# A change to a kernel

A Trainium2 kernel in Tile. Each change is traced through the code before it is run; then its result is given, and at the end why.

## The inputs

From the reference program:

~~~python
D_MODEL = 1024
BATCH = 1
SEQ = 512
DEPTH = 1
MIX_WIDTH = D_MODEL
NSA_WIDTH = MIX_WIDTH // 2
NSA_HEAD_DIM = 64
NSA_HEADS = NSA_WIDTH // NSA_HEAD_DIM
NSA_KV_HEADS = 2
NSA_GROUP = NSA_HEADS // NSA_KV_HEADS
NSA_KV_WIDTH = NSA_KV_HEADS * NSA_HEAD_DIM
CMP_STRIDE = 16
CMP_BLOCK = 2 * CMP_STRIDE
CMP_HIDDEN = 4 * NSA_HEAD_DIM
SEL_BLOCK = 64
N_SELECT = 16
WINDOW = 512
Q_BLOCK = 128
FORCED_SCORE = 1.0e4
MLSTM_WIDTH = MIX_WIDTH - NSA_WIDTH
MLSTM_HEADS = 4
MLSTM_V_DIM = MLSTM_WIDTH // MLSTM_HEADS
MLSTM_QK_DIM = MLSTM_V_DIM // 2
MLSTM_QK_WIDTH = MLSTM_HEADS * MLSTM_QK_DIM
MLSTM_CHUNK = 64
CONV_WIDTH = 4
REL_BUCKETS = 32
REL_MAX_DISTANCE = 128
MEM_TOKENS = 256
XATTN_HEADS = 4
XATTN_HEAD_DIM = D_MODEL // XATTN_HEADS
D_FF = -(-8 * D_MODEL // (3 * 256)) * 256
NORM_EPS = 1e-6
NEG_INF = -1.0e30
IN_WIDTH = sum(IN_SIZES)
IN_OFFSETS = tuple(int(o) for o in np.cumsum(IN_SIZES)[:-1])
kernel_name = 'hymba_nsa_mlstm_hybrid_layer'
~~~

The reference program's inputs, by name, type and shape:

~~~text
x: float32 [1, 512, 1024]
mem: float32 [1, 256, 1024]
rel_bias: float32 [8, 32]
mix_norm_pre: float32 [1, 1024]
w_in: float32 [1, 1024, 2848]
cmp_pos_k: float32 [1, 32, 64]
cmp_pos_v: float32 [1, 32, 64]
cmp_w1_k: float32 [1, 2048, 256]
cmp_w2_k: float32 [1, 256, 64]
cmp_w1_v: float32 [1, 2048, 256]
cmp_w2_v: float32 [1, 256, 64]
conv_w: float32 [1, 4, 512]
conv_b: float32 [1, 512]
mlstm_gate_bias: float32 [1, 2, 4]
mlstm_norm: float32 [1, 512]
w_out: float32 [1, 1024, 1024]
mix_norm_post: float32 [1, 1024]
xattn_norm_pre: float32 [1, 1024]
mem_norm: float32 [1, 1024]
w_xq: float32 [1, 1024, 1024]
w_xkv: float32 [1, 1024, 2048]
w_xo: float32 [1, 1024, 1024]
xattn_norm_post: float32 [1, 1024]
ffn_norm_pre: float32 [1, 1024]
w_gate_up: float32 [1, 1024, 5632]
w_down: float32 [1, 2816, 1024]
ffn_norm_post: float32 [1, 1024]
~~~

## The kernel

This version passes the check below. Parts that the changes do not touch are left out, as marked.

~~~python
import math
from contextlib import ExitStack
import concourse.bass as bass
import concourse.tile as tile
from concourse import mybir
from concourse._compat import with_exitstack
F32 = mybir.dt.float32
F32R = mybir.dt.float32r
AF = mybir.ActivationFunctionType
OP = mybir.AluOpType
AX = mybir.AxisListType
P = 128
S = 512
D = 1024
NT = S // P
KT = D // P
HD = 64
NH = 8
M = 256
FF = 2816
EPS = 1e-6
BIG = 1.0e30
DBG = None
# ... lines 24 to 40 left out
def hybrid_layer(ctx, tc, a, out):
    nc = tc.nc
    ENT = ctx.enter_context
    cst = ENT(tc.tile_pool(name="cst", bufs=1))
    rp = ENT(tc.tile_pool(name="rp", bufs=2))
    wp = ENT(tc.tile_pool(name="wp", bufs=4))
    tp = ENT(tc.tile_pool(name="tp", bufs=4))
    sl = ENT(tc.tile_pool(name="sl", bufs=6))
    yp = ENT(tc.tile_pool(name="yp", bufs=16))
    gp = ENT(tc.tile_pool(name="gp", bufs=24))
    sm = ENT(tc.tile_pool(name="sm", bufs=1))
    dr = ENT(tc.tile_pool(name="dr", bufs=1, space=bass.MemoryType.DRAM))
    psum = tc.tile_pool(name="psA", bufs=1, space=bass.MemoryType.PSUM, reuse_waits="tile")
    ps = psum.__enter__()
    BUFS = {"sc": 3, "tr": 2, "pv": 1, "d": 2}
    POOLPRE = False
    XP = 400
    AP = 400
    MP = 400
    x, mem = a["x"][0], a["mem"][0]
    def dbg(name, ap):
        if DBG is not None:
            DBG(nc, name, ap)
    def bank(tag, name=None):
        return ps.tile([P, 512], F32, tag=tag, name=name or "bk_" + tag, bufs=BUFS[tag])
    def slot(shape, dt=F32, name="slot"):
        return sl.tile(shape, dt, tag="S", name=name)
    def gran(shape=(P, 512), dt=F32, name="gran"):
        return gp.tile(list(shape), dt, tag="G", name=name)
    def ygran(shape=(P, 512), dt=F32, name="y"):
        return yp.tile(list(shape), dt, tag="Y", name=name)
    def sgran(shape=(P, 512), dt=F32, name="s"):
        return gp.tile(list(shape), dt, tag="s", name=name, bufs=7)
    def w4(shape, dt=F32, name="w4"):
        return wp.tile(shape, dt, tag="W", name=name)
    def x4(shape, dt=F32, name="x4"):
        return tp.tile(shape, dt, tag="T", name=name)
    def rawt(shape, name="raw"):
        return rp.tile(shape, F32, tag="raw", name=name)
    def small(shape, name, bufs=2):
        return sm.tile(shape, F32, tag=name, name=name, bufs=bufs)
    def split(hi, lo, src, eng=None, scale=None):
        if scale is None:
            nc.scalar.activation(hi, src, AF.Copy)
            (eng or nc.vector).tensor_tensor(lo, src, hi.bitcast(F32), op=OP.subtract)
        else:
            nc.scalar.activation(hi, src, AF.Copy, scale=scale)
            nc.vector.scalar_tensor_tensor(lo, src, scale, hi.bitcast(F32), op0=OP.mult, op1=OP.subtract)
    def kview(w):
        return w.rearrange("(k p) c -> p k c", p=P)
    w_in = a["w_in"][0]
    wv = kview(w_in)
    cc = cst.tile([P, 257], F32, name="cc")
    nc.scalar.dma_start(cc[:, 0:128], a["consts"][:, 0:128])
    ident, cmask, rowmask = cc[:, 0:128], cc[:, 128:256], cc[:, 256:257]
    mhalf = cst.tile([P, 8], F32, name="mhalf")
    nc.vector.memset(mhalf, -0.5)
    def gain_bc(ap):
        g = [sgran(name="gain") for _ in range(2)]
        for n in range(2):
            nc.scalar.dma_start(g[n], ap[:, 512 * n:512 * n + 512].to_broadcast([P, 512]))
        return g
    class Big:
        def __init__(self, name="hT"):
            self.h = [slot([P, 4, 512], F32R, name=name + "h") for _ in range(2)]
            self.l = [slot([P, 4, 512], F32R, name=name + "l") for _ in range(2)]
        def hi(self, k, c0=0, c1=512):
            return self.h[k // 4][:, k % 4, c0:c1]
        def lo(self, k, c0=0, c1=512):
            return self.l[k // 4][:, k % 4, c0:c1]
        def store(self, g, c0, c1, src):
            split(self.h[g][:, :, c0:c1], self.l[g][:, :, c0:c1], src)
    class Fine:
        def __init__(self, name, n=512, take=None):
            self.name, self.n, self.t, self.take = name, n, {}, take or gran
        def get(self, k):
            if k not in self.t:
                if self.n == 512:
                    self.t[k] = tuple(self.take((P, 512), F32R, name=self.name + q) for q in "hl")
                else:
                    g = gran((P, 2, self.n), F32R, name=self.name)
                    self.t[k] = (g[:, 0, :], g[:, 1, :])
            return self.t[k]
        def hi(self, k, c0=0, c1=None):
            return self.get(k)[0][:, c0:c1 or self.n]
        def lo(self, k, c0=0, c1=None):
            return self.get(k)[1][:, c0:c1 or self.n]
    def rstd_of(ss, n, scale=None):
        e = small([P, n], "rs_e", 4)
        if scale is None:
            nc.vector.tensor_scalar(e, ss, EPS, None, op0=OP.add)
        else:
            nc.vector.tensor_scalar(e, ss, scale, EPS, op0=OP.mult, op1=OP.add)
        r = small([P, n], "rs_r", 4)
        nc.gpsimd.tensor_tensor(r, e, mhalf[:, 0:n], op=OP.pow)
        return r
    def prenorm(xi, i, gain, H, tag="tr"):
        ss = small([P, 1], "ss", 4)
        xn = x4([P, D], name="xn")
        nc.scalar.activation(xn, xi, AF.Square, scale=1.0 / 32.0, accum_out=ss)
        r = rstd_of(ss, 1)
        for g in range(2):
            c = slice(512 * g, 512 * g + 512)
            eng = nc.gpsimd if g == 1 and POOLPRE else nc.vector
            eng.scalar_tensor_tensor(xn[:, c], xi[:, c], r, gain[g], op0=OP.mult, op1=OP.mult)
            b = bank(tag, "bk_pn")
            for k in range(4):
                kk = 4 * g + k
                nc.tensor.transpose(b[:, 128 * k:128 * k + 128], xn[:, 128 * kk:128 * kk + 128], ident)
            b3 = b.rearrange("p (k t) -> p k t", k=4)
            H.store(g, 128 * i, 128 * i + 128, b3)
    def square_sum(ss, src, junk):
        nc.scalar.activation(junk, src, AF.Square, scale=1.0 / 32.0, accum_out=ss)
    def post_first(b, gain):
        t = gran(name="yo")
        ss = small([P, 1], "ss0", 4)
        square_sum(ss, b, t)
        nc.vector.tensor_scalar(ss, ss, EPS, None, op0=OP.add)
        nc.vector.tensor_tensor(t, b, gain[0], op=OP.mult)
        return t, ss
    def post_second(first, b, gain, xi, xo):
        t0, ss0 = first
        t1 = gran(name="yo")
        junk = x4([P, 512], name="pn")
        ss = small([P, 1], "ss1", 4)
        square_sum(ss, b, junk)
        nc.vector.tensor_tensor(t1, b, gain[1], op=OP.mult)
        e = small([P, 1], "rs_e", 4)
        nc.gpsimd.tensor_tensor(e, ss, ss0, op=OP.add)
        r = small([P, 1], "rs_r", 4)
        nc.gpsimd.tensor_tensor(r, e, mhalf[:, 0:1], op=OP.pow)
        for n, t in enumerate((t0, t1)):
            c = slice(512 * n, 512 * n + 512)
            nc.vector.scalar_tensor_tensor(xo[:, c], t, r, xi[:, c], op0=OP.mult, op1=OP.add)
    def mm3(o, wh, wl, xh, xl, start, stop):
        nc.tensor.matmul(o, lhsT=wl, rhs=xh, start=start, stop=False)
        nc.tensor.matmul(o, lhsT=wh, rhs=xl, start=False, stop=False)
        nc.tensor.matmul(o, lhsT=wh, rhs=xh, start=False, stop=stop)
    def dense_T(*args, **kw):
        for _ in dense_tiles(*args, **kw):
            pass
    def dense_tiles(w, c0, nt, X, evac, n=512, tag="d", eng=None):
        raw = rawt([P, KT, 128 * nt])
        if isinstance(c0, int):
            nc.sync.dma_start(raw, kview(w)[:, :, c0:c0 + 128 * nt])
        else:
            for j, c in enumerate(c0):
                nc.sync.dma_start(raw[:, :, 128 * j:128 * j + 128], kview(w)[:, :, c:c + 128])
        for j in range(nt):
            hi, lo = w4([P, KT, P], F32R, name="whi"), w4([P, KT, P], F32R, name="wlo")
            split(hi, lo, raw[:, :, 128 * j:128 * j + 128], eng)
            b = bank(tag, "bk_dT")
            for k in range(KT):
                mm3(b[:, 0:n], hi[:, k], lo[:, k], X.hi(k), X.lo(k), k == 0, k == KT - 1)
            evac(j, b)
            yield
    def dense_N(*args, **kw):
        for _ in dense_steps(*args, **kw):
            pass
    def dense_steps(w, c0, X, nt, evac, tag="d"):
        banks = [bank(tag, "bk_dN") for _ in range(nt)]
        for g in range(2):
            raw = rawt([P, 4, 512])
            nc.sync.dma_start(raw, kview(w)[:, 4 * g:4 * g + 4, c0:c0 + 512])
            for q in range(2):
                hi, lo = w4([P, 2, 512], F32R, name="whi"), w4([P, 2, 512], F32R, name="wlo")
                split(hi, lo, raw[:, 2 * q:2 * q + 2, :])
                if 2 * g + q:
# ... lines 209 to 213 left out
                        mm3(banks[i], X.hi(kk, *t), X.lo(kk, *t), hi[:, k], lo[:, k], kk == 0, kk == KT - 1)
        for i in range(nt):
            evac(i, banks[i])
    def hold(w, c0):
        W = []
        for g in range(2):
            raw = rawt([P, 4, 512])
            nc.sync.dma_start(raw, kview(w)[:, 4 * g:4 * g + 4, c0:c0 + 512])
            for k in range(4):
                W.append((gran((P, 512), F32R, name="whi"), gran((P, 512), F32R, name="wlo")))
                split(*W[-1], raw[:, k, :])
        return W
    def dense_R(W, X, nt, evac, tag="d"):
        for i in range(nt):
            b = bank(tag, "bk_dR")
            t = (128 * i, 128 * i + 128)
            for k in range(KT):
                mm3(b, X.hi(k, *t), X.lo(k, *t), *W[k], k == 0, k == KT - 1)
            evac(i, b)
    H = Big()
    g_row = sgran((1, 2, 256), name="g_row")
    g_row2 = sgran((1, 2, 256), name="g_row")
    ones = cst.tile([1, P], F32, name="ones")
    nc.vector.memset(ones, 1.0)
    g_in = []
    for n, g in enumerate((g_row, g_row2)):
        nc.scalar.dma_start(g.rearrange("o a b -> o (a b)"), a["mix_norm_pre"][:, 512 * n:512 * n + 512])
        b = bank("tr", "bk_g")
        nc.tensor.matmul(b, lhsT=ones, rhs=g.rearrange("o a b -> o (a b)"), start=True, stop=True)
        t = sgran(name="gain")
        nc.vector.tensor_copy(t, b)
        g_in.append(t)
    gb = cst.tile([P, 8], F32, name="gb")
    nc.scalar.dma_start(gb, a["mlstm_gate_bias"][0].rearrange("(o i) h -> o (i h)", o=1).to_broadcast([P, 8]))
    gt_all = cst.tile([P, NT, 24], F32, name="gt_all")
    gl = cst.tile([P, NT, 8], F32, name="gl")
    vst = [gran((P, 4, P), F32R, name="vst") for _ in range(NT)]
    mvx = []
    wa, wm = [], []
    xin = [None] * NT
    def load_x(i):
        if i % 2 == 0:
            xin[i] = slot([P, 2, D], name="xin")
            xin[i + 1] = xin[i][:, 1, :]
            xin[i] = xin[i][:, 0, :]
        nc.sync.dma_start(xin[i], x[128 * i:128 * i + 128, :])
    def load_a(g):
        raw = rawt([P, 4, 288])
        k = slice(4 * g, 4 * g + 4)
        nc.sync.dma_start(raw[:, :, 0:128], wv[:, k, 896:1024])
        nc.sync.dma_start(raw[:, :, 128:280], wv[:, k, 1152:1304])
        nc.sync.dma_start(raw[:, :, 280:288], wv[:, k, 2328:2336])
        for k in range(4):
            hi, lo = gran((P, 288), F32R, name="wah"), gran((P, 288), F32R, name="wal")
            split(hi, lo, raw[:, k, :])
            wa.append((hi, lo))
    def load_m(g):
        raw = rawt([P, 4, 512])
        nc.sync.dma_start(raw, wv[:, 4 * g:4 * g + 4, 1816:2328])
        for k in range(4):
            hi, lo = ygran((P, 512), F32R, name="wmh"), ygran((P, 512), F32R, name="wml")
            split(hi, lo, raw[:, k, :])
            wm.append((hi, lo))
    load_x(0)
    load_a(0)
# ... lines 279 to 286 left out
    rbT = cst.tile([33, NH], F32, name="rbT")
    nc.vector.memset(rbT, 1.0)
    with nc.allow_non_contiguous_dma(reason="256 numbers"):
        nc.scalar.dma_start(rbT[0:32, :], a["rel_bias"].rearrange("h b -> b h"))
    fb = w4([8, 384], name="fb")
# ... lines 292 to 294 left out
    fd = dr.tile([P, NH, 384], F32, name="fd")
# ... lines 296 to 299 left out
    def load_bias(h):
        nB[h] = ygran(name="nB")
        nc.sync.dma_start(nB[h][:, 256:512], bass.AP(tensor=fd.tensor, offset=fd.offset + 127 + 384 * h,
                                                       ap=[[NH * 384 - 1, P], [1, 256]]))
        nc.gpsimd.tensor_copy(nB[h][:, 0:256], nB[h][:, 256:257].to_broadcast([P, 256]))
    for i in range(NT):
        prenorm(xin[i], i, g_in, H)
    nc.scalar.dma_start(cc[:, 128:257], a["consts"][:, 128:257])
    for i in range(NT):
# ... lines 309 to 319 left out
        if i % 2 == 0:
            mvx.append(slot([P, 2, 4, 258], F32R, name="mvx"))
            nc.gpsimd.memset(mvx[-1][:, :, :, 256:258].bitcast(F32), 1.0)
        m = mvx[-1][:, i % 2]
        split(m[:, :, 0:128], m[:, :, 128:256], b.rearrange("p (h d) -> p h d", h=4))
# ... lines 325 to 332 left out
    nc.scalar.activation(e_, e_, AF.Exp, scale=-1.0)
    nc.vector.tensor_scalar(z_, e_, 2.0, None, op0=OP.add)
    nc.vector.reciprocal(z_, z_)
    nc.vector.tensor_tensor(z_, e_, z_, op=OP.mult)
    nc.vector.tensor_tensor(z2, z_, z_, op=OP.mult)
    nc.vector.tensor_scalar(p_, z2, 1.0 / 17.0, None, op0=OP.mult)
    for c in range(7, 0, -1):
        nc.vector.scalar_tensor_tensor(p_, p_, 1.0 / (2 * c + 1), z2, op0=OP.add, op1=OP.mult)
    nc.vector.scalar_tensor_tensor(p_, p_, 1.0, z_, op0=OP.add, op1=OP.mult)
    nc.vector.tensor_scalar(e_, f_, 0.0, None, op0=OP.min)
    nc.vector.scalar_tensor_tensor(f_, p_, -2.0, e_, op0=OP.mult, op1=OP.add)
    ir, lr, mr, br_ = (gran((4, 512), name="rows") for c in range(4))
    for c, dst in ((0, ir), (4, lr)):
        b = bank("tr", "bk_rows")
# ... lines 347 to 359 left out
    rd = dr.tile([4, 512], F32, name="rd")
# ... lines 361 to 364 left out
    ub = cst.tile([P, 14, 4], F32, name="ub")
    bu = bank("tr", "bk_bu")
    gap = small([4, NT, NT], "gap", 1)
    for j in range(NT):
        for i in range(j, NT):
# ... lines 370 to 372 left out
            if i > j:
                if i == j + 1:
                    nc.vector.tensor_copy(gap[:, j, i:i + 1], tot[:, j:j + 1])
                else:
                    nc.vector.tensor_tensor(gap[:, j, i:i + 1], gap[:, j, i - 1:i], tot[:, i - 1:i], op=OP.add)
                t = small([4, P], "ug")
                nc.vector.tensor_scalar(t, src, gap[:, j, i:i + 1], None, op0=OP.add)
                src = t
            nc.tensor.transpose(bu[:, c:c + 4], src, ident[0:4, 0:4])
# ... lines 382 to 384 left out
    pcT = cst.tile([P, NT, P], F32, name="pcT")
    def compressed(kv, i):
# ... lines 387 to 394 left out
        pc = small([P, n, 32], "pc")
        nc.gpsimd.memset(pc, 0.0)
        x0 = 384 - 128 * i + 31
        for h in range(n):
# ... lines 399 to 404 left out
        sc = small([P, n, 1], "sc")
        nc.vector.tensor_reduce(sc, v, axis=AX.X, op=OP.add)
# ... lines 407 to 409 left out
        if i == 0:
            nc.vector.tensor_scalar(cf, cf, rowmask, None, op0=OP.mult)
        nc.vector.tensor_tensor(v, v, cf.to_broadcast([P, n, nv]), op=OP.mult)
        b = bank("tr", "bk_pcT")
        nc.tensor.transpose(b[:, 0:128], pc.rearrange("p h c -> p (h c)"), ident)
        nc.scalar.activation(pcT[:, i], b[:, 0:128], AF.Copy)
    cw = cst.tile([P, 4, 4], F32, name="cw")
    cb = cst.tile([P, 4], F32, name="cb")
    hn = cst.tile([P, 4], F32, name="hn")
    with nc.allow_non_contiguous_dma(reason="a few numbers per channel"):
        for c in range(4):
            nc.scalar.dma_start(cw[:, c, :], a["conv_w"][0][:, 128 * c:128 * c + 128].rearrange("w p -> p w"))
        nc.scalar.dma_start(cb, a["conv_b"][0].rearrange("(c p) -> p c", p=P))
        nc.scalar.dma_start(hn, a["mlstm_norm"][0].rearrange("(c p) -> p c", p=P))
    nc.vector.tensor_scalar(hn, hn, 0.5, None, op0=OP.mult)
    zc, sg = {}, {}
    def ev_conv(base):
        def f(j, b):
            c = base + j
            u = gran(name="u")
            y = zc[c] = gran(name="zc")
            nc.scalar.activation(u, b, AF.Copy)
            nc.vector.tensor_scalar(y, u, cw[:, c, 3:4], cb[:, c:c + 1], op0=OP.mult, op1=OP.add)
            for w in range(3):
                d = 3 - w
                nc.vector.scalar_tensor_tensor(y[:, d:512], u[:, 0:512 - d], cw[:, c, w:w + 1], y[:, d:512],
                                               op0=OP.mult, op1=OP.add)
            nc.scalar.activation(u, y, AF.Tanh, scale=0.5)
            nc.vector.scalar_tensor_tensor(y, u, 1.0, y, op0=OP.add, op1=OP.mult)
        return f
    def ev_mo(base):
        def f(j, b):
            c = base + j
            sg[c] = gran(name="sg")
            nc.scalar.activation(sg[c], b, AF.Tanh, scale=0.5)
            nc.vector.tensor_scalar(sg[c], sg[c], 1.0, hn[:, c:c + 1], op0=OP.add, op1=OP.mult)
        return f
    t0s, wid = [0, 128, 256, 256], [512, 384, 256, 256]
    km, ym = {}, {}
    def mlstm_scores(h):
        o = h % 2
        qm = gran((P, 512), F32R, name="qm")
        r = slice(64 * o, 64 * o + 64)
        kA = gran((P, 512), F32R, name="kmA")
        stack_q(zc[h // 2][r], qm, 64 * o, 0.5)
        dup(kA, zc[2 + h // 2][r], 0.0625)
        if o == 0:
            km["B"] = gran((P, 512), F32R, name="kmB")
        kB = km["B"]
        nc.vector.scalar_tensor_tensor(kB[r], zc[2 + h // 2][r], 0.0625, kA[r].bitcast(F32), op0=OP.mult, op1=OP.subtract)
        rb = gran(name="rb")
        nc.scalar.dma_start(rb, rd[h:h + 1, :].to_broadcast([P, 512]))
        dg = gran((P, NT, P), name="dg")
        nc.gpsimd.tensor_tensor(dg, rb.rearrange("p (i t) -> p i t", i=NT),
                                cmask.rearrange("p (o t) -> p o t", o=1).to_broadcast([P, NT, P]), op=OP.add)
        sT = []
        for j in range(NT):
            b = bank("sc", "bk_ms")
            n = wid[j]
            c = slice(128 * j, 128 * j + 128)
            nc.tensor.matmul(b[:, 0:n], lhsT=kA[:, c], rhs=qm[:, t0s[j]:512], start=True, stop=False)
            nc.tensor.matmul(b[:, 0:n], lhsT=kB[r, c], rhs=qm[r, t0s[j]:512], start=False, stop=True)
            W = sgran(name="W")
            if j == 3:
                nc.gpsimd.memset(W[:, 0:128], 0.0)
            for i in range(j, NT):
                src = dg[:, j, :] if i == j else rb[:, 128 * i:128 * i + 128]
                c = 128 * i - t0s[j]
                nc.scalar.activation(W[:, c:c + 128], src, AF.Exp, bias=ub[:, idx[i, j], h:h + 1])
            nc.vector.tensor_tensor(W[:, 0:n], W[:, 0:n], b[:, 0:n], op=OP.mult)
            if n > 256:
                hl = [ygran((P, 512), F32R, name="s" + q)[:, 0:n] for q in "hl"]
            else:
                hl = ygran((P, 2, 256), F32R, name="sT")
                hl = [hl[:, q, :] for q in range(2)]
            split(*hl, W[:, 0:n], nc.gpsimd)
            sT.append(hl)
        return sT
    def mlstm_out(h, sT):
        hnat = gran((P, NT, P), name="hnat")
        ss = small([P, NT], "mss")
        for i in range(NT):
            b = bank("tr", "bk_mn")
            for j in range(i + 1):
                c = 128 * i - t0s[j]
                for q in range(2):
                    nc.tensor.matmul(b[:, 0:258], lhsT=sT[j][q][:, c:c + 128], rhs=mvx[j // 2][:, j % 2, h, :],
                                     start=j == 0 and q == 0, stop=j == i and q == 1)
            dn = small([P, 1], "dn", 4)
            nc.vector.scalar_tensor_tensor(dn, b[:, 256:257], -1.0, ub[:, 10 + i, h:h + 1], op0=OP.mult, op1=OP.max)
            nc.vector.tensor_tensor(dn, b[:, 256:257], dn, op=OP.max)
            nc.vector.reciprocal(dn, dn)
            t1 = small([P, P], "mt1")
            nc.scalar.activation(t1, b[:, 128:256], AF.Copy, scale=dn)
            nc.vector.scalar_tensor_tensor(hnat[:, i, :], b[:, 0:128], dn, t1, op0=OP.mult, op1=OP.add)
            nc.scalar.activation(t1, hnat[:, i, :], AF.Square, accum_out=ss[:, i:i + 1])
        r = rstd_of(ss, NT, 1.0 / 128.0)
        b = bank("pv", "bk_mt")
        for i in range(NT):
            nc.vector.tensor_scalar(hnat[:, i, :], hnat[:, i, :], r[:, i:i + 1], None, op0=OP.mult)
            nc.tensor.transpose(b[:, 128 * i:128 * i + 128], hnat[:, i, :], ident)
        ym[h] = gran(name="ym")
        nc.vector.tensor_tensor(ym[h], b, sg[h], op=OP.mult)
    posT = {}
    for n in ("k", "v"):
        pt = small([16, P], "pt", 1)
        nc.scalar.dma_start(pt, a["cmp_pos_" + n][0].rearrange("(j r) d -> j (r d)", r=2))
        b = bank("tr", "bk_pos")
        nc.tensor.transpose(b[:, 0:16], pt, ident[0:16, 0:16])
        posT[n] = cst.tile([P, 16], F32, name="posT" + n)
        nc.vector.tensor_copy(posT[n], b[:, 0:16])
    Xb = {}
    def ev_kcvc(j, b):
        n = "kv"[j]
        Xb[n] = [gran((P, 8, 64), name="Xb") for _ in range(2)]
        for X in Xb[n]:
            nc.gpsimd.memset(X, 0.0)
        for kv in range(2):
            for r in range(2):
# ... lines 529 to 535 left out
    def dup(A, src, s=1.0):
        for r in (0, 64):
            nc.scalar.activation(A[r:r + 64], src, AF.Copy, scale=s)
    def stack_q(src, dst, hi, scale):
        lo = 64 - hi
        nc.scalar.activation(dst[hi:hi + 64], src, AF.Copy, scale=scale)
        nc.vector.scalar_tensor_tensor(dst[lo:lo + 64], src, scale, dst[hi:hi + 64].bitcast(F32),
                                       op0=OP.mult, op1=OP.subtract)
    kst = {}
    def ev_k(br):
        def f(j, b):
            A = [ygran((P, 512), F32R, name="kA") for kv in range(2)]
            B = ygran((P, 512), F32R, name="kB")
            for kv in range(2):
                dup(A[kv], b[64 * kv:64 * kv + 64, :])
            for kv in range(2):
                r = slice(64 * kv, 64 * kv + 64)
                nc.vector.tensor_tensor(B[r], b[r, :], A[kv][r].bitcast(F32), op=OP.subtract)
            kst[br] = (A, B)
        return f
    qst = {}
    def ev_q(base):
        def f(j, b):
            for o in range(2):
                t = gran((P, 512), F32R, name="qst")
                h = base + 2 * j + o
                stack_q(b[64 * o:64 * o + 64, :], t, 64 * (h // 4), -0.125)
                qst[h] = t
        return f
    kcmp = cst.tile([P, 64], F32, name="kcmp")
    vz = cst.tile([P, 2, 4, 64], F32, name="vz")
    nc.gpsimd.memset(vz, 0.0)
    hb, w1r = {}, {}
    def comp_load(n, g):
        w1r[n, g] = [ygran((P, 2, 256), name="w1") for _ in range(4)]
        for q in range(4):
            k = 8 * g + 2 * q
            nc.sync.dma_start(w1r[n, g][q], kview(a["cmp_w1_" + n][0])[:, k:k + 2, :])
    def comp_mm(n, g):
        if g == 0:
            hb[n] = [bank("sc", "bk_hb") for _ in range(2)]
        for k in range(8):
            kk = 8 * g + k
            for c in range(2):
                nc.tensor.matmul(hb[n][c][:, 0:64], lhsT=w1r[n, g][k // 2][:, k % 2, 128 * c:128 * c + 128], rhs=Xb[n][g][:, k, :],
                                 start=kk == 0, stop=kk == 15)
    def comp_out(n):
        hid = small([P, 2, 64], "hid", 1)
        th = small([P, 2, 64], "th", 1)
        for c in range(2):
            nc.scalar.activation(th[:, c, :], hb[n][c][:, 0:64], AF.Tanh, scale=0.5)
            nc.vector.scalar_tensor_tensor(hid[:, c, :], th[:, c, :], 1.0, hb[n][c][:, 0:64], op0=OP.add, op1=OP.mult)
        w2 = small([P, 2, 2, 64], "w2")
        for q in range(2 if n == "k" else 1):
            nc.scalar.dma_start(w2[:, :, q, :], a["cmp_w2_" + n][0].rearrange("(c p) d -> p c d", p=P))
        b = bank("pv", "bk_cmp")
        if n == "k":
            for c in range(2):
                nc.tensor.matmul(b[:, 0:64], lhsT=w2[:, c].rearrange("p q d -> p (q d)"), rhs=hid[:, c, :],
                                 start=c == 0, stop=c == 1)
            nc.scalar.activation(kcmp, b[:, 0:64], AF.Copy, scale=0.5)
        else:
            hid4 = gran((P, 4, P), name="hid4")
            nc.vector.tensor_copy(hid4.rearrange("p v (g b) -> p v g b", g=4),
                                  hid.rearrange("p c (v o b) -> p (c v) o b", v=2, o=1).to_broadcast([P, 4, 4, 32]))
            for kv in range(2):
                for c in range(2):
                    nc.tensor.matmul(b[:, 64 * kv:64 * kv + 64], lhsT=hid4[:, 2 * c + kv, :],
                                     rhs=w2[:, c, 0, :], start=c == 0, stop=c == 1)
                for g in range(4):
                    nc.scalar.activation(vz[32 * g:32 * g + 32, kv, g, :], b[32 * g:32 * g + 32, 64 * kv:64 * kv + 64],
                                         AF.Copy, scale=0.5)
    class Mem:
        def __init__(self):
            self.t = [[gran((P, 2, M), F32R, name="mem" + q) for q in "hl"] for _ in range(4)]
        def hi(self, k, c0=0, c1=M):
            return self.t[k // 2][0][:, k % 2, c0:c1]
        def lo(self, k, c0=0, c1=M):
            return self.t[k // 2][1][:, k % 2, c0:c1]
        def store(self, g, c0, c1, src):
            for q in range(2):
                split(*(t[:, :, c0:c1] for t in self.t[2 * g + q]), src[:, 2 * q:2 * q + 2, :])
    w_xkv = a["w_xkv"][0]
    Kx = Fine("Kx", M)
    Vx = {}
    def ev_kx(base):
        def f(j, b):
            split(Kx.hi(base + j), Kx.lo(base + j), b[:, 0:M])
        return f
    def ev_vx(c):
        def f(i, b):
            Vx[i, c] = (gran((P, 512), F32R, name="Vh"), gran((P, 512), F32R, name="Vl"))
            split(*Vx[i, c], b)
        return f
    def mem_norm():
        g_mem = gain_bc(a["mem_norm"])
        G = Mem()
        mi = rawt([P, 2, D])
        nc.sync.dma_start(mi, mem.rearrange("(i p) c -> p i c", p=P))
        for i in range(2):
            prenorm(mi[:, i, :], i, g_mem, G)
        return G
    Y = Fine("yT", take=ygran)
    yr = {}
    def scores(kv, i, pr):
        n = 128 * (i + 1)
        nn = max(n, 256)
        sums = small([P, 2, 2], "sums", 3)
        pt = {}
        for br in range(2):
            for hh in range(2):
# ... lines 647 to 650 left out
                A, B = kst[br]
                nc.tensor.matmul(b[:, 0:nn], lhsT=qst[h][:, t], rhs=A[kv][:, 0:nn], start=True, stop=False)
                nc.tensor.matmul(b[:, 0:nn], lhsT=qst[h][r, t], rhs=B[r, 0:nn], start=False, stop=True)
                s = sgran()
                mx = small([P, 1], "mx", 6)
                nc.vector.tensor_tensor_reduce(out=s[:, 0:n], in0=b[:, 0:n], in1=nB[h][:, 384 - 128 * i:384 - 128 * i + n],
# ... lines 657 to 663 left out
        for br in range(2):
            for hh in range(2):
                s = pt[br, hh]
                c = cf[:, br, hh:hh + 1]
                if (br, hh) == (1, 0):
                    nc.scalar.activation(s[:, 0:n], s[:, 0:n], AF.Copy, scale=c)
                else:
                    eng = nc.gpsimd if (br, hh) == (1, 1) else nc.vector
                    eng.tensor_scalar(s[:, 0:n], s[:, 0:n], c, None, op0=OP.mult)
        return pt
    def values(kv, i, pr, pt):
        m = i + 1
        pTs = []
        rows = [(br, hh) for br in range(2) for hh in range(2)]
        per = {1: 2, 2: 2}.get(m, 1)
        for r0 in range(0, 4, per):
            br, hh = rows[r0]
            if hh == 0:
                pTs.append([x4([P, m, 2, P], F32R, name="pT" + q) for q in "hl"])
            b = bank("tr")
            for z in range(per):
                for j in range(m):
                    nc.tensor.transpose(b[:, 128 * (m * z + j):128 * (m * z + j) + 128],
                                        pt[br, hh + z][:, 128 * j:128 * j + 128], ident)
            b3 = b[:, 0:128 * m * per].rearrange("p (h j t) -> p j h t", h=per, j=m)
            split(*(t[:, :, hh:hh + per, :] for t in pTs[br]), b3)
        b = bank("pv")
        o = b[:, 0:256].rearrange("p (h t) -> p h t", h=2)
        mms = [(br, j, q) for br in range(2) for j in range(m) for q in range(2)]
        for br, j, q in mms:
            nc.tensor.matmul(o, lhsT=vst[j][:, 2 * br + kv, :], rhs=pTs[br][q][:, j],
                             start=(br, j, q) == mms[0], stop=(br, j, q) == mms[-1])
            if (br, j, q) == mms[0]:
                for hh in range(2):
                    nc.tensor.matmul(o[0:64, hh, :], lhsT=vz[:, kv, 2 * pr + hh, :], rhs=pcT[:, i, :],
                                     start=False, stop=False)
        t1 = small([64, 256], "t1")
        nc.scalar.activation(t1, b[64:128, 0:256], AF.Copy)
        kt = 2 * kv + pr
        if i == 0:
            yr[kt] = gran(name="yr")
        for hh in range(2):
            nc.vector.tensor_tensor(yr[kt][64 * hh:64 * hh + 64, 128 * i:128 * i + 128],
                                    b[0:64, 128 * hh:128 * hh + 128], t1[:, 128 * hh:128 * hh + 128], op=OP.add)
        if i == NT - 1:
            split(Y.hi(kt), Y.lo(kt), yr[kt], nc.gpsimd)
    def run(tiles, n=99):
        for _ in range(n):
            if next(tiles, run) is run:
                break
    def prio():
        return tc.high_priority(offset=AP)
    def out_of(h):
        with prio():
            mlstm_out(h, sT[h])
    def scores_of(h):
        with prio():
            sT[h] = mlstm_scores(h)
    def conv_pair(c):
        return dense_tiles(w_in, (1304 + 128 * c, 1560 + 128 * c), 2, H, lambda j, b: ev_conv(2 * j)(c, b))
    sT = {}
    run(conv_pair(0))
    run(dense_tiles(w_in, 2336, 2, H, ev_mo(0)))
    scores_of(0)
    run(conv_pair(1))
    out_of(0)
    scores_of(1)
    run(dense_tiles(w_in, 2336 + 256, 2, H, ev_mo(2)))
    out_of(1)
    scores_of(2)
    run(dense_tiles(w_in, 512, 2, H, ev_kcvc))
    out_of(2)
    scores_of(3)
    for c0, nt, ev, n, g in ((768, 1, ev_k(0), "k", 0), (1024, 1, ev_k(1), "k", 1),
                             (0, 2, ev_q(0), "v", 0), (256, 2, ev_q(4), "v", 1)):
        tiles = dense_tiles(w_in, c0, nt, H, ev)
        run(tiles, 1)
        comp_load(n, g)
        run(tiles)
        comp_mm(n, g)
        if n == "k" and g == 0:
            out_of(3)
        if g:
            comp_out(n)
    for h in range(NH):
        load_bias(h)
    Ym = [slot([P, 4, 512], F32R, name="ym" + q) for q in "hl"]
    for h in range(4):
        Y.t[4 + h] = tuple(t[:, h, :] for t in Ym)
        split(*Y.t[4 + h], ym[h], nc.gpsimd)
    with prio():
        G = mem_norm()
    kx = (t for c in range(4) for t in dense_tiles(w_xkv, 256 * c, 2, G, ev_kx(2 * c), n=M, eng=nc.gpsimd))
    units = [(kv, i, pr) for kv in range(2) for i in range(NT) for pr in range(2)]
    prev = None
    for n, u in enumerate(units):
        with prio():
            if u[2] == 0:
                compressed(u[0], u[1])
            pt = scores(*u)
            if prev:
                values(*prev[0], prev[1])
        prev = (u, pt)
        if n % 2:
            run(kx, 1)
    values(*prev[0], prev[1])
    run(kx)
    psum.__exit__(None, None, None)
    psum = tc.tile_pool(name="psB", bufs=1, space=bass.MemoryType.PSUM, reuse_waits="tile")
    ps = psum.__enter__()
    BUFS.clear()
    BUFS.update({"b": 4, "tr": 2, "d": 2})
    g_post = gain_bc(a["mix_norm_post"])
    g_pre = gain_bc(a["xattn_norm_pre"])
    x1 = [slot([P, 2, D], name="x1") for _ in range(2)]
    for i in range(2):
        nc.scalar.dma_start(x1[i], x[256 * i:256 * i + 256, :].rearrange("(i p) c -> p i c", p=P))
    def res(i):
        return x1[i // 2][:, i % 2, :]
    w_out = a["w_out"][0]
    first = {}
    def ev_first(gain):
        def f(i, b):
            first[i] = post_first(b, gain)
        return f
    H2 = Big()
    def ev_second(i, b):
        post_second(first[i], b, g_post, res(i), res(i))
        prenorm(res(i), i, g_pre, H2)
    dense_N(w_out, 0, Y, NT, ev_first(g_post), "b")
    dense_N(w_out, 512, Y, NT, ev_second, "b")
    for c in range(2):
        dense_N(w_xkv, D + 512 * c, G, 2, ev_vx(c))
    Qx, Ox = Fine("Qx", take=ygran), Fine("Ox", take=ygran)
    def ev_qx(base):
        def f(j, b):
            split(Qx.hi(base + j), Qx.lo(base + j), b, scale=-0.0625)
        return f
    def xhead(h, tag="b"):
        pT = [x4([P, 2, 512], F32R, name="xpT" + q) for q in "hl"]
        for i2 in range(2):
            b = bank(tag, "bk_xs")
            for z in range(2):
                t = (256 * i2 + 128 * z, 256 * i2 + 128 * z + 128)
                o = b[:, 256 * z:256 * z + 256]
                for d in range(2):
                    mm3(o, Qx.hi(2 * h + d, *t), Qx.lo(2 * h + d, *t), Kx.hi(2 * h + d), Kx.lo(2 * h + d), d == 0, d == 1)
            mn = small([P, 2], "xmn", 3)
            nc.vector.tensor_reduce(mn, b.rearrange("p (z m) -> p z m", z=2), axis=AX.X, op=OP.min)
            s = sgran((P, 2, M), name="xs")
            su = small([P, 2], "xsu", 3)
            for z in range(2):
# ... lines 816 to 820 left out
            for z in range(2):
                nc.vector.tensor_scalar(s[:, z, :], s[:, z, :], rc[:, z:z + 1], None, op0=OP.mult)
                for mt in range(2):
                    c = 256 * mt + 128 * z
# ... lines 825 to 836 left out
    for h in range(3):
        dense_T(w_xq, 256 * h + 256, 2, H2, ev_qx(2 * h + 2))
        if h == 2:
            w_second = hold(w_xo, 512)
        with tc.high_priority(offset=XP):
            xhead(h)
    g_post2 = gain_bc(a["xattn_norm_post"])
    g_pre2 = gain_bc(a["ffn_norm_pre"])
    xo_first = dense_steps(w_xo, 0, Ox, NT, ev_first(g_post2), "b")
    for _ in range(3):
        next(xo_first)
    with tc.high_priority(offset=XP):
        xhead(3, "d")
    for _ in xo_first:
        pass
    H3 = Big()
    def ev_second2(i, b):
        post_second(first[i], b, g_post2, res(i), res(i))
        prenorm(res(i), i, g_pre2, H3)
    dense_R(w_second, Ox, NT, ev_second2, "b")
    NF = FF // P
    Gf = Fine("gT")
    for k in range(8):
        Gf.t[k] = tuple(ygran((P, 512), F32R, name="gT" + q) for q in "hl")
    for k in range(2):
        gs = x4([P, 2, 512], F32R, name="gT")
        Gf.t[NF - 2 + k] = (gs[:, 0, :], gs[:, 1, :])
    w_gu = a["w_gate_up"][0]
    def halves():
        W, bs = [], []
        for u in range(2):
            raw = rawt([P, KT, 256])
            nc.sync.dma_start(raw, kview(w_gu)[:, :, FF * u:FF * u + 256])
            for j in range(2):
                c = slice(128 * j, 128 * j + 128)
                if u == 0:
                    hl = [w4([P, KT, P], F32R, name="whi") for _ in range(2)]
                    split(*hl, raw[:, :, c])
                    W.append([[t[:, k] for k in range(KT)] for t in hl])
                else:
                    hl = [[gran((P, 4, P), F32R, name="whi") for _ in range(2)] for _ in range(2)]
                    for g in range(2):
                        split(hl[0][g], hl[1][g], raw[:, 4 * g:4 * g + 4, c])
                    W.append([[t[k // 4][:, k % 4] for k in range(KT)] for t in hl])
                bs.append(bank("b", "bk_dT"))
        for h in range(2):
            t = (256 * h, 256 * h + 256)
# ... lines 884 to 887 left out
    for f in range(NF // 2):
        sil = {}
        def kg(j, b):
            sil[j] = sgran(name="sil")
            nc.scalar.activation(sil[j], b, AF.Silu)
        def ku(j, b):
            t = sil[j]
            nc.vector.tensor_tensor(t, t, b, op=OP.mult)
            k = 2 * f + j
            split(Gf.hi(k), Gf.lo(k), t, nc.gpsimd)
        if f == 0:
            bs = halves()
# ... lines 900 to 905 left out
        dense_T(w_gu, FF + 256 * f, 2, H3, ku, tag="b")
    g_post3 = gain_bc(a["ffn_norm_post"])
    wd = kview(a["w_down"][0])
    psum.__exit__(None, None, None)
    ps = ENT(tc.tile_pool(name="psC", bufs=1, space=bass.MemoryType.PSUM, reuse_waits="tile"))
    BUFS["f"] = 8
    bk = [[bank("f", "bk_ff") for _ in range(2)] for _ in range(NT)]
    LAST = 6
    tail = []
    for g in range(NF // 2):
        raw = rawt([P, 2, D])
        nc.sync.dma_start(raw, wd[:, 2 * g:2 * g + 2, :])
        for q in range(2):
            k = 2 * g + q
            if NF - LAST <= k < NF - 2:
                w2 = slot([P, 2, D], F32R, name="wd")
                hi, lo = w2[:, 0, :], w2[:, 1, :]
            else:
                hi, lo = w4([P, D], F32R, name="whi"), w4([P, D], F32R, name="wlo")
            split(hi, lo, raw[:, q, :])
            if k >= NF - LAST:
                tail.append((k, hi, lo))
                continue
            for i in range(NT):
                t = (128 * i, 128 * i + 128)
                for n in range(2):
                    c = slice(512 * n, 512 * n + 512)
                    mm3(bk[i][n], Gf.hi(k, *t), Gf.lo(k, *t), hi[:, c], lo[:, c], k == 0, False)
    for i in range(NT):
        t = (128 * i, 128 * i + 128)
# ... lines 936 to 944 left out
_INS = ['x', 'mem', 'rel_bias', 'mix_norm_pre', 'w_in', 'cmp_pos_k', 'cmp_pos_v', 'cmp_w1_k', 'cmp_w2_k', 'cmp_w1_v',
        'cmp_w2_v', 'conv_w', 'conv_b', 'mlstm_gate_bias', 'mlstm_norm', 'w_out', 'mix_norm_post', 'xattn_norm_pre',
        'mem_norm', 'w_xq', 'w_xkv', 'w_xo', 'xattn_norm_post', 'ffn_norm_pre', 'w_gate_up', 'w_down', 'ffn_norm_post']
def build(inputs):
    import numpy as np
    import concourse.bacc as bacc
    nc = bacc.Bacc("TRN2", target_bir_lowering=False, num_devices=1)
    arrays, args = {}, {}
    for name in _INS + ["consts"]:
        v = np.ascontiguousarray(inputs[name] if name != "consts" else host_constants())
        arrays[f"in_{name}_dram"] = v
        args[name] = nc.dram_tensor(f"in_{name}_dram", v.shape, mybir.dt.from_np(v.dtype), kind="ExternalInput").ap()
    o = nc.dram_tensor("out_0_dram", (1, S, D), F32, kind="ExternalOutput").ap()
    with tile.TileContext(nc, schedule_with_timeline_sim=True) as tc:
        hybrid_layer(tc, args, o)
    return nc, arrays
def kernel(**inputs):
    from concourse.bass_utils import run_bass_kernel_spmd
    nc, arrays = build(inputs)
    r = run_bass_kernel_spmd(nc, [arrays], core_ids=[0])
    return r.results[0]["out_0_dram"]
~~~

## The check

Each version is built for the chip and then run in the instruction-level simulator with its race detector on. The run must end, and the outputs must be finite and agree with the reference within bounds. A version can fail by a data race, a semaphore race, a deadlock, NaN or inf, wrong values, a read of memory that it has not written, or a refusal by the build. The simulator fills memory that was never written with NaN and refuses most reads of bytes that still belong to an earlier tile. Tile gives a tile its slot at its first write; tiles of one tag take their slots in the order in which the code first writes them, while other ready work may be reordered; a deadlock over slots is found when the kernel is built.

## Change 1, to the kernel above

~~~diff
--- before.py
+++ after.py
@@ -47,7 +47,7 @@
     tp = ENT(tc.tile_pool(name="tp", bufs=4))
     sl = ENT(tc.tile_pool(name="sl", bufs=6))
     yp = ENT(tc.tile_pool(name="yp", bufs=16))
-    gp = ENT(tc.tile_pool(name="gp", bufs=24))
+    gp = ENT(tc.tile_pool(name="gp", bufs=17))
     sm = ENT(tc.tile_pool(name="sm", bufs=1))
     dr = ENT(tc.tile_pool(name="dr", bufs=1, space=bass.MemoryType.DRAM))
     psum = tc.tile_pool(name="psA", bufs=1, space=bass.MemoryType.PSUM, reuse_waits="tile")
@@ -67,6 +67,8 @@
         return sl.tile(shape, dt, tag="S", name=name)
     def gran(shape=(P, 512), dt=F32, name="gran"):
         return gp.tile(list(shape), dt, tag="G", name=name)
+    def mgran(shape=(P, 512), dt=F32, name="m"):
+        return gp.tile(list(shape), dt, tag="m", name=name, bufs=8)
     def ygran(shape=(P, 512), dt=F32, name="y"):
         return yp.tile(list(shape), dt, tag="Y", name=name)
     def sgran(shape=(P, 512), dt=F32, name="s"):
@@ -95,8 +97,8 @@
     ident, cmask, rowmask = cc[:, 0:128], cc[:, 128:256], cc[:, 256:257]
     mhalf = cst.tile([P, 8], F32, name="mhalf")
     nc.vector.memset(mhalf, -0.5)
-    def gain_bc(ap):
-        g = [sgran(name="gain") for _ in range(2)]
+    def gain_bc(ap, take=None):
+        g = [(take or sgran)(name="gain") for _ in range(2)]
         for n in range(2):
             nc.scalar.dma_start(g[n], ap[:, 512 * n:512 * n + 512].to_broadcast([P, 512]))
         return g
@@ -118,7 +120,7 @@
                 if self.n == 512:
                     self.t[k] = tuple(self.take((P, 512), F32R, name=self.name + q) for q in "hl")
                 else:
-                    g = gran((P, 2, self.n), F32R, name=self.name)
+                    g = self.take((P, 2, self.n), F32R, name=self.name)
                     self.t[k] = (g[:, 0, :], g[:, 1, :])
             return self.t[k]
         def hi(self, k, c0=0, c1=None):
@@ -220,7 +222,8 @@
             raw = rawt([P, 4, 512])
             nc.sync.dma_start(raw, kview(w)[:, 4 * g:4 * g + 4, c0:c0 + 512])
             for k in range(4):
-                W.append((gran((P, 512), F32R, name="whi"), gran((P, 512), F32R, name="wlo")))
+                take = mgran if g else gran
+                W.append((take((P, 512), F32R, name="whi"), take((P, 512), F32R, name="wlo")))
                 split(*W[-1], raw[:, k, :])
         return W
     def dense_R(W, X, nt, evac, tag="d"):
@@ -264,7 +267,7 @@
         nc.sync.dma_start(raw[:, :, 128:280], wv[:, k, 1152:1304])
         nc.sync.dma_start(raw[:, :, 280:288], wv[:, k, 2328:2336])
         for k in range(4):
-            hi, lo = gran((P, 288), F32R, name="wah"), gran((P, 288), F32R, name="wal")
+            hi, lo = gran((P, 288), F32R, name="wah"), mgran((P, 288), F32R, name="wal")
             split(hi, lo, raw[:, k, :])
             wa.append((hi, lo))
     def load_m(g):
@@ -448,18 +451,18 @@
     km, ym = {}, {}
     def mlstm_scores(h):
         o = h % 2
-        qm = gran((P, 512), F32R, name="qm")
+        qm = mgran((P, 512), F32R, name="qm")
         r = slice(64 * o, 64 * o + 64)
-        kA = gran((P, 512), F32R, name="kmA")
+        kA = mgran((P, 512), F32R, name="kmA")
         stack_q(zc[h // 2][r], qm, 64 * o, 0.5)
         dup(kA, zc[2 + h // 2][r], 0.0625)
         if o == 0:
-            km["B"] = gran((P, 512), F32R, name="kmB")
+            km["B"] = mgran((P, 512), F32R, name="kmB")
         kB = km["B"]
         nc.vector.scalar_tensor_tensor(kB[r], zc[2 + h // 2][r], 0.0625, kA[r].bitcast(F32), op0=OP.mult, op1=OP.subtract)
-        rb = gran(name="rb")
+        rb = mgran(name="rb")
         nc.scalar.dma_start(rb, rd[h:h + 1, :].to_broadcast([P, 512]))
-        dg = gran((P, NT, P), name="dg")
+        dg = mgran((P, NT, P), name="dg")
         nc.gpsimd.tensor_tensor(dg, rb.rearrange("p (i t) -> p i t", i=NT),
                                 cmask.rearrange("p (o t) -> p o t", o=1).to_broadcast([P, NT, P]), op=OP.add)
         sT = []
@@ -486,7 +489,7 @@
             sT.append(hl)
         return sT
     def mlstm_out(h, sT):
-        hnat = gran((P, NT, P), name="hnat")
+        hnat = mgran((P, NT, P), name="hnat")
         ss = small([P, NT], "mss")
         for i in range(NT):
             b = bank("tr", "bk_mn")
@@ -508,7 +511,9 @@
         for i in range(NT):
             nc.vector.tensor_scalar(hnat[:, i, :], hnat[:, i, :], r[:, i:i + 1], None, op0=OP.mult)
             nc.tensor.transpose(b[:, 128 * i:128 * i + 128], hnat[:, i, :], ident)
-        ym[h] = gran(name="ym")
+        if h % 2 == 0:
+            ym[h] = x4([P, 2, 512], name="ym")
+            ym[h], ym[h + 1] = (ym[h][:, q, :] for q in range(2))
         nc.vector.tensor_tensor(ym[h], b, sg[h], op=OP.mult)
     posT = {}
     for n in ("k", "v"):
@@ -580,12 +585,12 @@
                 nc.tensor.matmul(hb[n][c][:, 0:64], lhsT=w1r[n, g][k // 2][:, k % 2, 128 * c:128 * c + 128], rhs=Xb[n][g][:, k, :],
                                  start=kk == 0, stop=kk == 15)
     def comp_out(n):
-        hid = small([P, 2, 64], "hid", 1)
-        th = small([P, 2, 64], "th", 1)
+        ht = sgran((P, 2, 2, 64), name="hid")
+        hid, th = ht[:, 0], ht[:, 1]
         for c in range(2):
             nc.scalar.activation(th[:, c, :], hb[n][c][:, 0:64], AF.Tanh, scale=0.5)
             nc.vector.scalar_tensor_tensor(hid[:, c, :], th[:, c, :], 1.0, hb[n][c][:, 0:64], op0=OP.add, op1=OP.mult)
-        w2 = small([P, 2, 2, 64], "w2")
+        w2 = small([P, 2, 2, 64], "w2", 1)
         for q in range(2 if n == "k" else 1):
             nc.scalar.dma_start(w2[:, :, q, :], a["cmp_w2_" + n][0].rearrange("(c p) d -> p c d", p=P))
         b = bank("pv", "bk_cmp")
@@ -616,7 +621,7 @@
             for q in range(2):
                 split(*(t[:, :, c0:c1] for t in self.t[2 * g + q]), src[:, 2 * q:2 * q + 2, :])
     w_xkv = a["w_xkv"][0]
-    Kx = Fine("Kx", M)
+    Kx = Fine("Kx", M, mgran)
     Vx = {}
     def ev_kx(base):
         def f(j, b):
@@ -628,7 +633,7 @@
             split(*Vx[i, c], b)
         return f
     def mem_norm():
-        g_mem = gain_bc(a["mem_norm"])
+        g_mem = gain_bc(a["mem_norm"], mgran)
         G = Mem()
         mi = rawt([P, 2, D])
         nc.sync.dma_start(mi, mem.rearrange("(i p) c -> p i c", p=P))
@@ -726,18 +731,17 @@
     run(dense_tiles(w_in, 2336, 2, H, ev_mo(0)))
     scores_of(0)
     run(conv_pair(1))
+    scores_of(1)
     out_of(0)
-    scores_of(1)
     run(dense_tiles(w_in, 2336 + 256, 2, H, ev_mo(2)))
+    scores_of(2)
     out_of(1)
-    scores_of(2)
     run(dense_tiles(w_in, 512, 2, H, ev_kcvc))
+    scores_of(3)
     out_of(2)
-    scores_of(3)
     for c0, nt, ev, n, g in ((768, 1, ev_k(0), "k", 0), (1024, 1, ev_k(1), "k", 1),
-                             (0, 2, ev_q(0), "v", 0), (256, 2, ev_q(4), "v", 1)):
+                             (0, 1, ev_q(0), "v", 0), (128, 1, ev_q(2), "v", 1)):
         tiles = dense_tiles(w_in, c0, nt, H, ev)
-        run(tiles, 1)
         comp_load(n, g)
         run(tiles)
         comp_mm(n, g)
@@ -751,9 +755,7 @@
     for h in range(4):
         Y.t[4 + h] = tuple(t[:, h, :] for t in Ym)
         split(*Y.t[4 + h], ym[h], nc.gpsimd)
-    with prio():
-        G = mem_norm()
-    kx = (t for c in range(4) for t in dense_tiles(w_xkv, 256 * c, 2, G, ev_kx(2 * c), n=M, eng=nc.gpsimd))
+    fill = dense_tiles(w_in, 256, 2, H, ev_q(4), eng=nc.gpsimd)
     units = [(kv, i, pr) for kv in range(2) for i in range(NT) for pr in range(2)]
     prev = None
     for n, u in enumerate(units):
@@ -764,10 +766,15 @@
             if prev:
                 values(*prev[0], prev[1])
         prev = (u, pt)
-        if n % 2:
-            run(kx, 1)
+        if n in (1, 3) or n > 6:
+            run(fill, 1)
+        if n == 5:
+            run(fill)
+            with prio():
+                G = mem_norm()
+            fill = (t for c in range(4) for t in dense_tiles(w_xkv, 256 * c, 2, G, ev_kx(2 * c), n=M, eng=nc.gpsimd))
     values(*prev[0], prev[1])
-    run(kx)
+    run(fill)
     psum.__exit__(None, None, None)
     psum = tc.tile_pool(name="psB", bufs=1, space=bass.MemoryType.PSUM, reuse_waits="tile")
     ps = psum.__enter__()
@@ -856,6 +863,8 @@
     dense_R(w_second, Ox, NT, ev_second2, "b")
     NF = FF // P
     Gf = Fine("gT")
+    for k in range(16, 20):
+        Gf.t[k] = tuple(mgran((P, 512), F32R, name="gT" + q) for q in "hl")
     for k in range(8):
         Gf.t[k] = tuple(ygran((P, 512), F32R, name="gT" + q) for q in "hl")
     for k in range(2):
~~~

### Trace

1. The hunks in order.
- `gp` bufs 24 to 17: tag G has 17 slots of 2 KiB.
- New `mgran`: tag m, 8 slots of 2 KiB.
- `gain_bc` takes an allocator.
- `Fine.get` with n below 512 uses `self.take`.
- `hold`: 8 tiles in G (g=0), 8 in m (g=1).
- `load_a`: `wal` moves to m.
- `mlstm_scores`: `qm`, `kA`, `kmB`, `rb`, `dg` move to m.
- `mlstm_out`: `hnat` moves to m; `ym` becomes two [P,2,512] tiles of tag T.
- `comp_out`: `hid`, `th` share one tile of tag s; `w2` has bufs 1.
- `Kx` and `g_mem` move to m.
- `scores_of(h+1)` now precedes `out_of(h)`: tags Y, m, PSUM sc, tr, pv.
- The query tiles in the loop cover heads 0 to 3 only; `run(tiles, 1)` is removed, so `comp_load` (tag Y) comes first.
- Heads 4 to 7 come from `fill`; `mem_norm` moves into the unit loop.
- `Gf.t[16..19]` take 8 m tiles.

2. SBUF space. G and m go from 24 slots (48 KiB) to 25 slots (50 KiB). `hid` and `th` free 2 x 512 B, and `w2` frees 1024 B: 2048 B in all. Net growth is 0 bytes. `ht` is 1 KiB in a 2 KiB slot, and `ym` is 4 KiB, the size of `xn`.

3. Tag Y in the mLSTM phase. A head takes 2+2+1+1 = 6 tiles. After `scores_of(2)`, heads 1 and 2 are live: 12. `scores_of(3)` leaves heads 2 and 3: 12 of 16, and `out_of(2)` brings it to 6. No shortage here.

4. Tag Y in the compress loop, first trip ("k", 0). Head 3's 6 tiles are live until `out_of(3)`. `comp_load` writes 4 `w1`, making 10. `run(tiles)` runs `ev_k(0)`: 2 `kA` and 1 `kB`, making 13. `comp_mm` frees the 4 `w1`, `out_of(3)` frees 6; 3 stay. Second trip: 3+4+3 = 10. Third and last trips: 6+4 = 10. `load_bias` adds 8 `nB` to the 6 `kst` tiles: 14 of 16.

5. Tag Y in the unit loop. `Y.hi(kt)`, `Y.lo(kt)` are written at `i == NT - 1`. kt=0 (unit 6, valued at n=7) takes slots 15 and 16. kt=1 at n=8 needs two: `nB[0]`, `nB[1]` ended at n=6, as did more by n=7, if `scores` reads `nB[h]` per head. The lines 647 to 650 that set `h` are left out. This sequence is not altered by the diff, and the printed frees cover it.

6. Tag m. The 8 `wal` fill it; their readers are in left-out lines 309 to 319, before the mLSTM phase. Head 0 takes 5. Head 1 takes 4 more (`kmB` is shared): the ninth tile needs one of `qm`, `kA`, `rb`, `dg` of head 0, whose readers all lie inside `mlstm_scores(0)`. Those need only sc banks, s tiles and Y tiles, so they end. `hnat` then finds a slot. In the unit loop `g_mem` (2) is read only by `prenorm` in `mem_norm`, before the 8 `Kx` tiles. `hold` at h==2 asks for 8 m tiles while `Kx` 4 to 7 are still read by `xhead(2)` and `xhead(3)`, which come later in the code. Is that a cycle? The splits of g=1 hold one `raw` slot of 2 while they wait. `xo_first` then needs two `raw` tiles in turn through the other slot, before `xhead(3)`. Its first three steps split weights without `Kx`; `xhead(3)` needs `Qx`, T, s and "d" banks. The yield points of `dense_steps` are left out, so this is possible but unproven as a deadlock.

7. Tag G, 17 slots, up to the compress loop. Start: 4 `vst`, 8 `wah`, then rows (4) after `wah` ends; 16 at worst. mLSTM: `vst` 4, `zc` 4, `sg` 4, `u` 1, `Xb` 4 = 17 at the very most, and `zc` 0, 2 and `sg` 0, 1 have ended by `ev_kcvc`. Compress loop: `vst` 4, `Xb` 4, `qst` 4, `hid4` 1 = 13 plus the last `sg`. It fits.

8. Tag G in the unit loop. Units are n = 8kv + 2i + pr. Live at n=0: `vst` 4, `qst[0..3]` 4. `yr[0]` is written at n=1, `yr[1]` at n=2. `run(fill, 1)` at n=1 writes `qst[4]`, `qst[5]`; at n=3 `qst[6]`, `qst[7]`. Total: 4+4+2+4 = 14. At n=5 `run(fill)` only exhausts the generator. `mem_norm` then writes `Mem`: 4 x 2 = 8 G tiles. `prenorm` for i=0 stores g=0 (4 tiles), then g=1 (4 tiles). 14+8 = 22 against 17, so three tiles get slots and the fourth waits.

9. Who frees a G slot? `qst[0]`, `qst[1]` are last read by the scores of unit 6 (kv 0, i 3, pr 0), `qst[2]`, `qst[3]` by unit 7. `yr[0]` ends in `values` of unit 6, traced at n=7, `yr[1]` at n=8. These come later in the code, but ready work may be reordered, and none of them writes a new G tile: the next G first write is `yr[2]` at n=9. Five frees are needed; `qst[0..3]` give four, `yr[0]` the fifth.

10. Can those units run while `mem_norm` is stalled? Scores of units 6 and 7 use sc banks, s tiles and small tiles; `compressed(0, 3)` at n=6 takes `bank("tr", "bk_pcT")`. `prenorm` takes `bank(tag, "bk_pn")` with tag "tr", 2 slots, four times: A (i0,g0), B (i0,g1), C (i1,g0), D (i1,g1). All four are written in the code before any tr bank of n=6. A is released after its fourth tile gets a slot, B after tiles 5 to 8. With 3 free slots, A and B both stall, holding both tr slots. Scores of unit 6 and 7 need no tr bank in the printed lines. Tag s has 7 slots: unit 5's 4 `s` tiles are live until `values` of unit 5, traced at n=6, which transposes through `bank("tr")`, behind C and D.

11. Following that. Unit 6 needs 4 `s` tiles; 3 are free. Order (br,hh): (0,0), (0,1), (1,0) get tiles; (1,1) waits for one. Its matmuls go to an sc bank before `s = sgran()`, and the earlier banks were freed, so they can run: `qst[0]`, `qst[1]` are released. G gains 2: tiles 4 and 5 are written, A is released, C can proceed into tiles 1 to 4 and release. D takes a slot; B and D need tiles 6 to 8. Unit 7's matmuls: sc has 3 slots, one held by unit 6's (1,1). Unit 7's (0,0) and (0,1) take the other two and cannot be evacuated without `s` tiles. Its (1,0) and (1,1) matmuls get no bank, so `qst[2]`, `qst[3]` stay live. B and D hold both tr slots, `values` of unit 5 cannot free `s`, and `yr[0]` cannot end. Tiles 6 to 8 never get a slot: G waits on `qst[2]`, which waits on sc, on s, on tr, on G.

12. Remaining places. `ym` in T is read by the `Ym` splits before the units; `ev_q(2)` at column 128 gives h=2,3 with half `64 * (h // 4)` = 0. `Gf`: k 8 to 15 take 16 G slots, leaving one for the 8 `whi` of `halves`, which end before most of them. `fill` is run at n=7 to 14 for 8 tiles.

13. Weighing. The cycle of step 11 follows from slot counts and first-write order, on every schedule, and is found at build. It rests on `qst[h]` being heads 4kv+2pr+hh, which `vz[:, kv, 2 * pr + hh, :]` supports. The `hold` wait of step 6 is only possible and comes later. The forecast is a deadlock over slots.

Verdict before the run: it deadlocks (chance of passing: 10 in 100).

### Result

The version deadlocked.

~~~text
DeadlockException: Deadlock detected!
Tile pc_2940 (needed by I-2941, InstMemset from kernel.py::399) is waiting for a slot of tag 'pc' (without tag= or offset=, a tile's tag is its name) of pool 'sm' (bufs=2); all of that tag's slots are held by pc_2456, pc_2692.
Tile s_2500 (needed by I-2502, InstCustomDveAnt from kernel.py::661) is waiting for a slot of tag 's' (without tag= or offset=, a tile's tag is its name) of pool 'gp' (bufs=7); all of that tag's slots are held by s_2304, s_2311, s_2318, s_2325, s_2479, s_2486, s_2493.
Tile bk_sc_2573 (needed by I-2574, InstMatmult from kernel.py::657) is waiting for a slot of tag 'sc' of pool 'psA' (bufs=3); all of that tag's slots are held by bk_sc_2497, bk_sc_2559, bk_sc_2566.
Tile whi_2903 (needed by I-2905, InstActivation from kernel.py::86) is waiting for a slot of tag 'W' of pool 'wp' (bufs=4); all of that tag's slots are held by whi_2655, whi_2807, wlo_2656, wlo_2808.
Tile meml_2392 (needed by I-2421, InstTensorTensor from kernel.py::87) is waiting for a slot of tag 'G' of pool 'gp' (bufs=17); all of that tag's slots are held by memh_2387, memh_2389, memh_2391, meml_2388, meml_2390, qst_1779, qst_1782, qst_2011, qst_2014, qst_2201, qst_2204, vst_110, vst_111, vst_112, vst_113, yr_1977, yr_2100.
Tile raw_3364 (needed by I-3365, InstDMACopy from kernel.py::187) is waiting for a slot of tag 'raw' (without tag= or offset=, a tile's tag is its name) of pool 'rp' (bufs=2); all of that tag's slots are held by raw_2901, raw_3122.
Tile bk_pcT_2472 (needed by I-2473, InstMatmult from kernel.py::417) is waiting for a slot of tag 'tr' of pool 'psA' (bufs=2); all of that tag's slots are held by bk_pn_2415, bk_pn_2442.
If the tiles on a line above must be live at the same time, raise bufs= for their tag or give some of them another tag.
  line 972, in kernel: nc, arrays = build(inputs)
  line 967, in build: with tile.TileContext(nc, schedule_with_timeline_sim=True) as tc:
~~~

## Trying a fix

Steps 8 to 11 found it: `if n == 5` starts `mem_norm` against 12 live G tiles; `meml_2392` is its sixth, `bk_pn_2415` and `bk_pn_2442` hold both tr slots, and `s_2500` and `bk_sc_2573` wait in the same cycle. Behind it, `vst`, `qst[4..7]`, `Mem` and two `yr` need 18 of 17.

~~~diff
--- before.py
+++ after.py
@@ -707,5 +707,5 @@
         kt = 2 * kv + pr
         if i == 0:
-            yr[kt] = gran(name="yr")
+            yr[kt] = (ygran if kv else gran)(name="yr")
         for hh in range(2):
             nc.vector.tensor_tensor(yr[kt][64 * hh:64 * hh + 64, 128 * i:128 * i + 128],
@@ -769,5 +769,5 @@
         if n in (1, 3) or n > 6:
             run(fill, 1)
-        if n == 5:
+        if n == 7:
             run(fill)
             with prio():
~~~

After n=7, G holds 4 `vst`, 4 `qst` and `yr[1]`; 8 `Mem` tiles make exactly 17, and everything they wait for is traced earlier. In tag Y the second half holds 4 `kst`, 4 `nB` and 4 `Y` tiles, so two `yr` make 14 of 16. `Kx` still gets eight trips, n=8 to 15. Space is unchanged. Left-out lines and the `hold` wait on m remain risks, though `xhead(3)` appears able to end that wait. Chance of passing: 82 in 100.

The patched version passed the check.

The run confirms that both edits together build and pass; neither was tested alone, and it was not run on a chip. One number is off: at `if n == 5:` 14 G tiles are live, as step 8 counts, and 12 remain once two `qst` end. The patch cures the fault for the check. It puts `mem_norm` two units later in the code; `fill` and the smaller G stay. That `yr` had to move is counted only.

## Why change 1 failed

The rule comes from the message: a tile waits for a slot of its tag when all slots are held, so tiles that must be live together cannot exceed `bufs`. The original kernel had 24 G slots and wrote `Mem` before any `yr`: 4 `vst`, 8 `qst` and 8 `Mem` made 20, and two `yr` made 22. Its `Kx` tiles, then also in G, came on top of that, one on every second unit; the third, at n=5, could wait for the `qst` that end with unit 6. The same rule decides the second shortage, which no run showed by itself: moving a block later cures only the overlap with tiles that end, and `Mem` stays live until `ev_vx`.

On a chip. The build stops while the instructions are being ordered, so no program exists and nothing reaches a chip.

The trace in hindsight. Steps 8 and 11 decided it: 22 tiles against 17, then the cycle G, sc, s, tr, which the message bears out.

Step 6 is right that `Kx` 4 to 7 are still to be read when `hold` is traced at `h == 2`: `xhead(2)` reads `Kx` 4, 5 and `xhead(3)` reads 6, 7. Its `hold` doubt is settled for the patched version, which keeps those lines and builds.

Steps 5, 9 and 11, and the counts of the try, rested on the left-out lines that set `h`; step 6 on the left-out readers of `wal` and yields of `dense_steps`.

To carry over. When a change shrinks a tag's `bufs` or moves a block of tile writes into a loop, count that tag's live tiles at the new place and through the rest of the loop. If the count exceeds `bufs`, list what the waiting write holds (here its source PSUM banks) and check whether the work that frees the slots needs any of it, directly or through other waits.
